# A change to a kernel

A Trainium2 kernel in raw Bass. Each change is traced through the code before it is run; then its result is given, and at the end why.

## The inputs

From the reference program:

~~~python
D_MODEL = 1024
BATCH = 1
SEQ = 256
DEPTH = 2
N_EVEN = (DEPTH + 1) // 2
N_ODD = DEPTH // 2
RMS_EPS = 1e-6
DA_HEADS = 4
DA_HEAD_DIM = 64
DA_V_DIM = 2 * DA_HEAD_DIM
DA_QK_WIDTH = 2 * DA_HEADS * DA_HEAD_DIM
DA_V_WIDTH = DA_HEADS * DA_V_DIM
Q_BLOCK = 128
ROPE_THETA = 500000.0
ROT_DIM = DA_HEAD_DIM // 4
SUBLN_EPS = 1e-5
SC_WIDTH = 512
SC_GROUPS = 8
SC_KERNEL = 3
EVEN_IN_WIDTH = 2 * DA_QK_WIDTH + DA_V_WIDTH + 3 * SC_WIDTH
EVEN_MIX_WIDTH = DA_V_WIDTH + SC_WIDTH
DN_HEADS = 8
DN_HEAD_DIM = 128
DN_WIDTH = DN_HEADS * DN_HEAD_DIM
DN_CONV = 4
DN_CHUNK = 64
ODD_IN_WIDTH = 4 * DN_WIDTH + 2 * DN_HEADS
D_FF = 3584
N_EXPERTS = 8
TOP_K = 2
EXPERT_D_FF = 3584
MOE_BLOCK = 256
PLE_DIM = 256
kernel_name = "hybrid_diffattn_shortconv_gdn_moe_trunk"
~~~

The reference program's inputs, by name, type and shape:

~~~text
x: float32 [1, 256, 1024]
p: float32 [2, 1, 256, 256]
positions: int32 [1, 256]
ln_mix: float32 [2, 1024]
ln_ffn: float32 [2, 1024]
ln_ple: float32 [2, 1024]
ln_final: float32 [1024]
w_in_even: float32 [1, 1024, 3072]
w_out_even: float32 [1, 1024, 1024]
lam_q1: float32 [1, 64]
lam_k1: float32 [1, 64]
lam_q2: float32 [1, 64]
lam_k2: float32 [1, 64]
subln_gain: float32 [1, 128]
conv_w_short: float32 [1, 3, 512]
w_in_odd: float32 [1, 1024, 4112]
conv_w_qkv: float32 [1, 4, 3072]
a_log: float32 [1, 8]
dt_bias: float32 [1, 8]
onorm_gain: float32 [1, 128]
w_out_odd: float32 [1, 1024, 1024]
w1_dense: float32 [1, 1024, 3584]
w3_dense: float32 [1, 1024, 3584]
w2_dense: float32 [1, 3584, 1024]
w_router: float32 [1, 1024, 8]
w1_moe: float32 [1, 8, 1024, 3584]
w3_moe: float32 [1, 8, 1024, 3584]
w2_moe: float32 [1, 8, 3584, 1024]
w_ple_gate: float32 [2, 1024, 1024]
w_ple_proj: float32 [2, 256, 1024]
~~~

## The kernel

This version passes the check below. Parts that the changes do not touch are left out, as marked.

~~~python
import math
from contextlib import ExitStack
import numpy as np
import concourse.bass as bass
from concourse import mybir
F32 = mybir.dt.float32
F32R = mybir.dt.float32r
I32 = mybir.dt.int32
ALU = mybir.AluOpType
ACT = mybir.ActivationFunctionType
AX = mybir.AxisListType.X
P = 128
SEQ = 256
D = 1024
NT = SEQ // P
KC = D // P
RMS_EPS = 1e-6
# ... lines 18 to 22 left out
HALF_ROT = ROT // 2
# ... lines 24 to 26 left out
DN_TAPS = 4
# ... lines 28 to 30 left out
FJ = FF // 512
NE = 8
# ... lines 33 to 37 left out
PER_BLOCK = 6 * FJ
STEPS = 2 * FJ
# ... lines 40 to 45 stand in the diff
ROWS_IN = 16 * 7
SMALL_IN = 16 * 12
LEVELS = 6
HALF = P // 2
C_ID, C_UP, C_ONE, C_IOTA, C_LEV = 0, 128, 256, 384, 512
C_DIAG = C_LEV + LEVELS * HALF
C_BELOW = C_DIAG + HALF
C_FREQ = C_BELOW + P
C_EID = C_FREQ + HALF_ROT
# ... lines 55 to 57 left out
C_TOK = C_S16 + 2 * HEADS_D
# ... lines 59 to 71 left out
for ring in (RAW, SPLIT):
# ... lines 73 to 87 left out
    at = np.arange(HALF)
# ... lines 89 to 107 left out
    order = [(0, 0), (1, 0)]
# ... lines 109 to 113 left out
MOE_ORDER = [(m, s, part) for m, s in up_down_order(STEPS) for part in range(2)]
MOE_AT = {key: i for i, key in enumerate(MOE_ORDER)}
# ... lines 116 to 130 left out
def trunk(nc, a, out):
    ctx = ExitStack()
    with ctx:
        def sb(name, shape, dt=F32):
            return ctx.enter_context(nc.sbuf_tensor(name, shape, dt))
        def sem(name):
            return ctx.enter_context(nc.semaphore(name))
# ... lines 138 to 144 left out
        con = sb("con", [P, C_TOK])
# ... lines 146 to 161 left out
        rstd = sb("rstd", [P, 7, NT])
        eps6 = sb("eps6", [P, 1])
        eps5 = sb("eps5", [P, 3 + NT + 1])
        tok = eps5[:, 3:3 + NT + 1]
# ... lines 166 to 192 left out
        NBC = NE + MAX_OVER + 3
        ps = ctx.enter_context(nc.psum_tensor("ps", [P, 8, 512], F32))
        xs_both = x_both[:, :].rearrange("p (k u s) -> p k u s", k=KC, u=2)
        xs_hi, xs_lo = xs_both[:, :, 0, :], xs_both[:, :, 1, :]
        ident = con[:, C_ID:C_ID + P]
# ... lines 198 to 205 left out
        def over(ap, n):
            return ap.unsqueeze(1).broadcast_to([P, n, ap.shape[-1]])
# ... lines 208 to 216 left out
            def take(self, *dims, dt=F32):
                self.n += 1
                size = int(np.prod(dims))
                v = self.held.enter_context(nc.sbuf_tensor(f"{self.name}{self.n}", [P, size], dt))[:, :]
                if len(dims) == 1:
                    return v
                names = "abcd"[:len(dims)]
                return v.rearrange(f"p ({' '.join(names)}) -> p {' '.join(names)}",
                                   **dict(zip(names[1:], dims[1:])))
# ... lines 226 to 229 left out
        ar = Area("even")
# ... lines 231 to 252 left out
        ar = Area("ff")
# ... lines 254 to 271 left out
        y_hi = ar.take(D, dt=F32R)
        y_lo = ar.take(D, dt=F32R)
# ... lines 274 to 276 left out
        gslot = ar.take(2, 4)
        r_l = ar.take(NT, NE)
        r_gt = ar.take(NT, NE * NE)
        r_eq = ar.take(NT, NE * NE)
        r_rank = ar.take(NT, NE)
        r_m = ar.take(NT, NE)
# ... lines 283 to 295 left out
        posb = ar.take(NT, NBC)
        gateb = ar.take(NT, NBC)
        blk_i = ar.take(16, dt=I32)
# ... lines 299 to 304 stand in the diff
        PADW = DN_TAPS - 1 + SEQ
        upo = ar.take(4, 2, PADW)
# ... lines 307 to 346 left out
        p_in = sem("p_in")
# ... lines 348 to 354 stand in the diff
        qkT_ps, qkT_sb = sem("qkT_ps"), sem("qkT_sb")
# ... lines 356 to 361 left out
        silu_sb, gated_sb, gated_hi, gated_lo = sem("silu_sb"), sem("gated_sb"), sem("gated_hi"), sem("gated_lo")
# ... lines 363 to 370 stand in the diff
        bt_rdy, x1_rdy, x1_ps, x1_sb, p_ps, p_sb, x_ps, x_sb = (sem(x) for x in (
# ... lines 372 to 379 left out
        lg_exp, mk_max, rk_ps, tab_rdy = (sem(x) for x in ("lg_exp", "mk_max", "rk_ps", "tab_rdy"))
        m_sel, m_xg_ps, m_xhi, m_xlo, m_sT_ps, m_sT = (sem(x) for x in (
            "m_sel", "m_xg_ps", "m_xhi", "m_xlo", "m_sT_ps", "m_sT"))
        m_gTps, m_ysb, m_sc, m_add = (sem(x) for x in ("m_gTps", "m_ysb", "m_sc", "m_add"))
        m_hhi, m_hlo, m_y0, m_yhi, m_slot_ps, m_slot = (sem(x) for x in (
            "m_hhi", "m_hlo", "m_y0", "m_yhi", "m_slot_ps", "m_slot"))
# ... lines 386 to 392 stand in the diff
        OPEN_BANK = 7
# ... lines 394 to 397 left out
        G_BANK = (0, 1, 6, 7)
# ... lines 399 to 436 left out
        def _(sp):
# ... lines 438 to 453 left out
            sp.dma_start(h[:, 0, :], x_v[:, 0, :]).then_inc(x_in[0], 16)
            sp.dma_start(h[:, 1, :], x_v[:, 1, :]).then_inc(x_in[1], 16)
            for dst, src in rows_short:
                sp.dma_start(dst, src).then_inc(rows_in, 16)
            sp.dma_start(raw[:, 0, 0:1024].rearrange("p (k n) -> p k n", n=512), static[0][:, 0:2, :]).then_inc(first_in, 16)
            sp.dma_start(raw[:, 0, 1024:PIECE].rearrange("p (k n) -> p k n", n=512), static[0][:, 2:4, :]).then_inc(raw_in[0], 16)
            for n, src in enumerate(static):
                if n == 0:
                    continue
                if n == 4:
                    for dst, at in small:
                        sp.dma_start(dst, at, allow_slow_non_contiguous=True).then_inc(small_in, 16)
                if n >= RAW:
                    sp.wait_ge(lo_rdy, raw_free(n))
                if n == P_PROJ_O:
                    sp.wait_ge(u_ps, 4)
                put(RAW_SLOT[n], src)
            def expert_piece(e, i):
# ... lines 472 to 474 left out
                w = w[:, bass.ds(e, 1)]
                if m < 2:
                    w = w[:, :, 4 * part:4 * part + 4, j * 512:(j + 1) * 512]
# ... lines 478 to 493 stand in the diff
                b = Turn(extra, PLAIN)
                e = [sp.value_load(blk_i[0:1, bass.ds(b * 2 + u, 1)], min_val=0, max_val=NE - 1) for u in range(2)]
                for i in range(PER_PAIR):
                    sp.wait_ge(lo_rdy, b * PER_PAIR + (P_MOE + i - RAW + 1))
                    put(i % RAW, expert_piece(e[MOE_ORDER[i][1] // FJ], i))
            for i, src in enumerate(gate_w[1]):
                sp.wait_ge(lo_rdy, npair * PER_PAIR + (P_MOE + i - RAW + 1))
                put(i % RAW, src)
            out_v = out.rearrange("o (t p) d -> p (o t) d", p=P)
            for t in range(NT):
                sp.wait_ge(act_part, 2 + t + 1)
                sp.dma_start(out_v[:, t, 0:512], hn[:, t, 0:512]).then_inc(out_done, 16)
                sp.wait_ge(dve_part, 3 + t + 1)
                sp.dma_start(out_v[:, t, 512:D], hn[:, t, 512:D]).then_inc(out_done, 16)
            sp.wait_ge(out_done, 32 * NT)
        @block.tensor
        def _(pe):
# ... lines 511 to 517 left out
            def first(norm, k):
# ... lines 519 to 552 left out
            def turn_h(n, half, tiles=(0, 1)):
                for t in tiles:
                    for k in range(4):
                        at = (k % 2) * SEQ + t * P
                        chunk = slice((4 * half + k) * P, (4 * half + k + 1) * P)
# ... lines 558 to 560 left out
            def norm_x(n, tiles=range(NT)):
                for t in tiles:
                    pe.wait_ge(n_hn, NT * n + t + 1)
                    for k in range(KC):
# ... lines 565 to 571 stand in the diff
            norm_x(0, (0,))
            pe.wait_ge(rows_in, ROWS_IN)
            pe.transpose(ps[:, 6, 0:62], rows1[0:62, :], ident[0:62, 0:62])
            pe.transpose(ps[:, 6, 128:224], rows2[0:96, :], ident[0:96, 0:96]).then_inc(st_ps, 1)
# ... lines 576 to 588 left out
            pe.wait_ge(st_sb, 2)
# ... lines 590 to 749 left out
            def proj(n, c, j, t, bank):
                wh, wl = split_of(n, D)
                tok, cut = slice(t * P, (t + 1) * P), slice(j * 512, (j + 1) * 512)
# ... lines 753 to 873 left out
            def scores(t, g):
                bank = side_bank(("at", t, g))
                pe.wait_ge(cv_silu, 12)
                tok = slice(t * P, (t + 1) * P)
# ... lines 878 to 907 left out
            def gram(t):
                pe.wait_ge(d_exp, t + 1)
                pe.wait_ge(cv_silu, 4)
                own = lambda rows, hd, cols: kT[:, hd, t * P + rows.start:t * P + rows.stop]
# ... lines 912 to 1135 left out
            def gather(banks, opening=False):
                for q, bank in enumerate(banks):
                    for c in range(2):
                        for t in range(NT):
                            if opening and q == 0 and c == 0:
                                pe.wait_ge(half_done, 4 + t)
                            chunk = slice((2 * q + c) * P, (2 * q + c + 1) * P)
                            pe.matmul(ps[:, bank, c * SEQ:(c + 1) * SEQ], hn_hi[:, t, chunk], sel[:, t, :],
                                      start=(t == 0), stop=False)
# ... lines 1145 to 1150 stand in the diff
                        pe.wait_ge(m_ysb, b * 4 + (0 - 2 * SENT))
                    for c in range(2):
                        for t in range(NT):
                            chunk, to = slice((2 * q + c) * P, (2 * q + c + 1) * P), slice(c * SEQ, (c + 1) * SEQ)
                            pe.matmul(ps[:, G_OWN[q], to], hn_hi[:, t, chunk], sel[:, t, :], start=(t == 0), stop=False)
                            last = pe.matmul(ps[:, G_OWN[q], to], hn_lo[:, t, chunk], sel[:, t, :],
                                             start=False, stop=(t == NT - 1))
                    last.then_inc(m_xg_ps, 1)
            def slots(bank):
                for u in range(2):
                    for t in range(NT):
                        last = pe.matmul(ps[:, bank, 4 * u:4 * u + 4], sel[:, t, u * P:(u + 1) * P].bitcast(F32),
                                         gsel[:, u, t, :], start=(t == 0), stop=(t == NT - 1))
                last.then_inc(m_slot_ps, 1)
            def scatter(done):
                for half in range(2):
                    pe.wait_ge(m_ysb, done + (half + 1))
                    cut = slice(half * 512, (half + 1) * 512)
                    for t in range(NT):
                        tok = slice(t * P, (t + 1) * P)
# ... lines 1171 to 1176 left out
            pe.wait_ge(m_sel, 1)
            pe.wait_ge(pp_sb, 1)
            slots(4)
            def pair(b, opening, own, following):
# ... lines 1181 to 1197 left out
                def down(s, parts=(0, 1)):
                    for part in parts:
# ... lines 1200 to 1202 left out
                        for half in range(2):
                            for c in range(2):
                                at = (2 * part + c) * P
                                cut = slice(half * 512, (half + 1) * 512)
# ... lines 1207 to 1209 left out
                                               s % FJ == FJ - 1 and part == 1 and c == 1)
                            if s % FJ == FJ - 1 and part == 1 and half == 0:
# ... lines 1212 to 1218 stand in the diff
                    pe.wait_ge(m_slot, b + 1)
                    scatter(b * 4 + (-2 - 2 * SENT))
                up(0, 0)
                up(1, 0)
                if own:
                    pe.wait_ge(m_add, b * 8 + (0 - 4 * SENT))
                    slots_out(0)
                for s in range(STEPS):
                    final = s == STEPS - 1
                    if not final:
                        up(0, s + 1)
                    if not final or following:
                        pe.wait_ge(gated_sb, b * STEPS + (HALF_FJ + s + 1))
                        turn(2 * (s % 2), gated[:, s % 2, :], m_gTps)
# ... lines 1233 to 1241 stand in the diff
                    elif s == FJ:
                        pe.wait_ge(y_rdy, 4 * b + 2)
                    if opening and s == 0:
                        pe.wait_ge(m_slot, 1)
                        pe.wait_ge(pp_sb, 2 * NT)
                    elif s == 0 and not own:
                        pe.wait_ge(y_rdy, 4 * b)
                    if s == STEPS - 2 and not following:
                        down(s, (0,))
                        pe.wait_ge(gated_sb, b * STEPS + (HALF_FJ + STEPS))
                        turn(2 * ((s + 1) % 2), gated[:, (s + 1) % 2, :], m_gTps)
                        down(s, (1,))
                    else:
                        down(s)
# ... lines 1256 to 1265 stand in the diff
                b = Turn(extra, PLAIN)
                pair(b, False, True, False)
# ... lines 1268 to 1295 left out
        def _(act):
            count = [0]
            def link(ins):
                count[0] += 1
                ins.then_inc(act_link, 1)
                act.wait_ge(act_link, count[0])
# ... lines 1302 to 1314 left out
            def norm_std(n, h_wait):
                load_table(ACT.Sqrt)
                for t in range(NT):
                    h_wait(t)
                    link(act.activation(hn[:, t, :], h[:, t, :], ACT.Square, accum_out=ssq[:, n, t:t + 1]))
                    act.activation(std[:, n, t:t + 1], ssq[:, n, t:t + 1], ACT.Sqrt, scale=1.0 / D,
                                   bias=eps6[:, 0:1]).then_inc(n_std, 1)
# ... lines 1322 to 1336 left out
            def half_root(n, t):
                act.wait_ge(ss_eps, NT * (n - 1) + t + 1)
                act.activation(std[:, n, t:t + 1], ssh[:, n - 1, t, 1:2], ACT.Sqrt, scale=1.0 / D,
                               bias=epsh[:, n - 1, t:t + 1]).then_inc(n_std, 1)
# ... lines 1341 to 1347 stand in the diff
                    act.wait_ge(first_in, 16)
                else:
                    act.wait_ge(raw_in[RAW_SLOT[n]], 16)
                cut = slice(part * 2 * 512, (part + 1) * 2 * 512)
                act.activation(w_hi[:, n, cut], raw[:, RAW_SLOT[n], cut], ACT.Copy).then_inc(hi_rdy if part else act_part, 1)
            part_hi(0, 0)
            act.wait_ge(st_ps, 1)
            act.activation(gT[:, :], ps[:, 6, 0:62], ACT.Copy).then_inc(st_sb, 1)
            act.wait_ge(st_sb, 1)
# ... lines 1357 to 1368 left out
            for n in range(2):
                splits(P_QKV_E + 2 * n + 3)
                act.wait_ge(piece_used, P_QKV_E + 2 * n + 2)
                for t in range(NT):
                    act.activation(qk[:, t, n * 512:(n + 1) * 512], ps[:, 4 + 2 * n + t, :], ACT.Copy).then_inc(qkv_sb, 1)
# ... lines 1374 to 1489 left out
            def gate_out(j, t):
                act.activation(sgm[:, t, j * 512:(j + 1) * 512], ps[:, 4 + 2 * j + t, :], ACT.Sigmoid,
                               scale=rstd[:, 2, t:t + 1]).then_inc(sgm_sb, 1)
# ... lines 1493 to 1513 left out
            def small_out(i, width, bank):
                act.wait_ge(small_ps, i + 1)
                act.activation(small_t[i][0:width, :], ps[0:width, bank, :], ACT.Copy).then_inc(small_sb, 1)
# ... lines 1517 to 1519 left out
            act.activation(yexp[:, :, :], yneg[:, :, :], ACT.Exp)
# ... lines 1521 to 1527 stand in the diff
                act.wait_ge(cv_silu, i + 1)
# ... lines 1529 to 1531 left out
            def l2_out(u):
# ... lines 1533 to 1535 left out
                act.activation(s4[:, :], ps[:, 2 + SIDE_AT["l2", u] % 2, 0:SEQ], ACT.Copy).then_inc(l2_sb, 1)
            def tap(i):
                act.wait_ge(q_pad, i + 1)
# ... lines 1539 to 1542 left out
            def silu_conv(i):
                act.wait_ge(cv_done, i + 1)
                ch = 2 * QKV_ORDER[i]
                act.activation(qkvT[:, ch:ch + 2, :], qkvT[:, ch:ch + 2, :], ACT.Silu).then_inc(cv_silu, 1)
            def silu_z(j):
                act.wait_ge(piece_used, P_Z + 2 * j + 2)
                for t in range(NT):
                    act.activation(zs[:, t, j * 512:(j + 1) * 512], ps[:, t, :], ACT.Silu,
                                   scale=rstd[:, 3, t:t + 1]).then_inc(z_sb, 1)
# ... lines 1552 to 1696 left out
            def pair(b, opening, own, following):
# ... lines 1698 to 1704 left out
                def silu_of(s):
# ... lines 1706 to 1709 left out
                    act.activation(sil[:, s % 2, :], ps[:, 2 * (s % 2), :], ACT.Silu,
                                   scale=gslot[:, u, 1:2]).then_inc(silu_sb, 1)
                def slots_in(u):
                    act.wait_ge(m_sT_ps, b * 2 + (u + 1 - SENT))
                    act.activation(selT, ps[:, 6, 0:SEQ], ACT.Copy).then_inc(m_sT, 1)
                def y_first(u):
                    i = MOE_AT[2, u * FJ + FJ - 1, 1]
                    act.wait_ge(m_sT, b * 2 + (u + 1 - SENT))
                    for half in range(2):
# ... lines 1719 to 1722 left out
                        act.activation(y_hi[:, half * 512:(half + 1) * 512], ps[:, 4 + half, :], ACT.Copy,
                                       scale=gslot[:, u, 0:1]).then_inc(m_yhi, 1)
                def y_sum(u):
                    n = 2 * b + u
                    i = MOE_AT[2, u * FJ + FJ - 1, 1]
                    if n >= 2:
                        act.wait_ge(y_sent, 16 * (n - 1))
                    for half in range(2):
# ... lines 1731 to 1733 left out
                            act.wait_ge(piece_used, b * PER_PAIR + (P_MOE + i + 1))
                        act.activation(y_out[:, n % 2, half * 512:(half + 1) * 512], ps[:, 4 + half, :], ACT.Copy,
# ... lines 1736 to 1750 stand in the diff
                    tokens_hi(b * 4, G_OWN)
                if opening:
# ... lines 1753 to 1755 left out
                pieces(MOE_AT[1, 0, 1] + 2)
                if own:
                    slots_in(0)
                for s in range(STEPS):
# ... lines 1760 to 1772 left out
                    act.wait_ge(m_gTps, b * STEPS + (s + 1))
                    act.activation(g_hi[:, s % 2, :], ps[:, 2 * (s % 2), :], ACT.Copy).then_inc(gated_hi, 1)
# ... lines 1775 to 1779 left out
                else:
                    pieces(PER_PAIR)
# ... lines 1782 to 1788 stand in the diff
                b = Turn(extra, PLAIN)
                pair(b, False, True, False)
            def gate_piece(i):
# ... lines 1792 to 1794 left out
                act.activation(w_hi[:, i, :] if i < SPLIT else last_hi, raw[:, i % RAW, :], ACT.Copy).then_inc(hi_rdy, 1)
# ... lines 1796 to 1808 left out
            for n, (t, j) in enumerate(((0, 0), (1, 0), (0, 1))):
                act.wait_ge(gt_ps, n + 2)
                act.activation(sil[:, n % 2, :], ps[:, GATE_BANK[t][j], :], ACT.Sigmoid,
                               scale=rstd[:, 5, t:t + 1]).then_inc(sgm_sb, 1)
# ... lines 1813 to 1827 left out
            act.activation(std[:, 6, 1:2], ssq[:, 6, 1:2], ACT.Sqrt, scale=1.0 / D, bias=epsh[:, 5, 1:2]).then_inc(n_std, 1)
            for t in range(NT):
                act.wait_ge(rs_rdy, 5 * NT + t + 1)
                act.activation(hn[:, t, 0:512], hn[:, t, 0:512], ACT.Copy, scale=rstd[:, 6, t:t + 1]).then_inc(act_part, 1)
        @block.gpsimd
        def _(pool):
# ... lines 1834 to 1839 left out
            for i in range(3):
                pool.wait_ge(cv_silu, i + 1)
# ... lines 1842 to 1844 left out
            for t in range(NT):
                pool.wait_ge(lt_sb, t + 1)
                pool.tensor_tensor(bt[:, t, :].rearrange("p (h s) -> p h s", s=HALF),
                                   LT[:, t, :].rearrange("p (h s) -> p h s", s=HALF), over(level_mask(0), HEADS_D),
                                   ALU.mult).then_inc(bt_rdy, 1)
            for t in range(NT):
                for g in range(2):
                    pool.wait_ge(side_sb, SIDE_AT["at", t, g])
                    part = AT[:, t, 4 * g:4 * g + 4, :]
# ... lines 1854 to 1865 stand in the diff
                pool.indirect_dma_start(rows_sum, bass.IndirectOffsetOnAxis(slot_row[:, n:n + 1], 0), y_out[:, n % 2, :], None,
# ... lines 1867 to 1873 stand in the diff
            def link(ins):
                count[0] += 1
                ins.then_inc(dve_link, 1)
                dve.wait_ge(dve_link, count[0])
            def split(n, slot, hi_count):
                dve.wait_ge(hi_rdy, hi_count)
                dve.tensor_tensor(w_lo[:, n % SPLIT, :], raw[:, slot, :],
                                  w_hi[:, n % SPLIT, :].bitcast(F32), ALU.subtract).then_inc(lo_rdy, 1)
            ahead = [0]
            def splits(upto):
                while ahead[0] <= upto:
                    n = ahead[0]
                    split(n, RAW_SLOT[n], n + 1)
# ... lines 1887 to 1893 stand in the diff
                    link(dve.reciprocal(rstd[:, n, t:t + 1], std[:, n, t:t + 1]))
                    dve.tensor_scalar(hn[:, t, :], h[:, t, :], rstd[:, n, t:t + 1], None, ALU.mult).then_inc(n_hn, 1)
            def norm_lo(n, chunks=range(KC), hi=xs_hi, lo=xs_lo, pair=True):
                for k in chunks:
                    if pair:
                        dve.wait_ge(n_hi, KC * n + 2 * (k // 2) + 2)
                    dve.scalar_tensor_tensor(lo[:, x_at(n, k), :], norm_ps(n, k),
                                             gT[:, GAIN_AT[n] + k:GAIN_AT[n] + k + 1], hi[:, x_at(n, k), :].bitcast(F32),
                                             ALU.mult, ALU.subtract).then_inc(n_lo, 1)
            def half_eps(n, t):
                dve.wait_ge(ss_first, NT * (n - 1) + t + 1)
                dve.tensor_scalar(epsh[:, n - 1, t:t + 1], ssh[:, n - 1, t, 0:1], 1.0 / D, RMS_EPS,
                                  ALU.mult, ALU.add).then_inc(ss_eps, 1)
            def half_rstd(n, t):
                dve.wait_ge(n_std, NT * n + t + 1)
                dve.reciprocal(rstd[:, n, t:t + 1], std[:, n, t:t + 1]).then_inc(rs_rdy, 1)
            norm_hn(0)
            def part_lo(n, part):
# ... lines 1912 to 1916 left out
                dve.tensor_tensor(w_lo[:, n, cut], raw[:, RAW_SLOT[n], cut], w_hi[:, n, cut].bitcast(F32),
                                  ALU.subtract).then_inc(lo_rdy if part else dve_part, 1)
# ... lines 1919 to 2138 left out
            gate_in(1, 1)
            norm_lo(3, range(4, 8))
# ... lines 2141 to 2147 stand in the diff
                last = dve.tensor_scalar(ba[:, t, :], ps[:, 7, t * 16:(t + 1) * 16], rstd[:, 3, t:t + 1], None, ALU.mult)
            link(last)
            link(dve.tensor_tensor(ba[:, :, 8:16], ba[:, :, 8:16], over(dtb[:, :], NT), ALU.add))
# ... lines 2151 to 2156 left out
            dve.scalar_tensor_tensor(gdec[:, :, :], gdec[:, :, :], -1.0, over(ealog[:, :], NT), ALU.mult, ALU.mult).then_inc(neg_g, 1)
            def conv(i):
# ... lines 2159 to 2167 left out
                last.then_inc(cv_done, 1)
# ... lines 2169 to 2415 left out
            def select(b, sent=False):
                for t in range(NT):
                    select_rows(b, t)
                if sent:
                    select_tokens(b)
                select_gates(b).then_inc(m_sel, 1)
# ... lines 2422 to 2429 stand in the diff
                    dve.wait_ge(m_xhi, done + (q + 1))
                    for c in range(2):
                        k = 2 * q + c
                        last = dve.scalar_tensor_tensor(xg_lo[:, k, :], ps[:, bank, c * SEQ:(c + 1) * SEQ],
                                                        gT[:, GAIN_AT[4] + k:GAIN_AT[4] + k + 1],
                                                        xg_hi[:, k, :].bitcast(F32), ALU.mult, ALU.subtract)
# ... lines 2436 to 2438 left out
            for t in range(NT):
                other, own = over(r_l[:, t, :], NE), along(r_l[:, t, :], NE)
# ... lines 2441 to 2446 left out
            dve.tensor_scalar(r_m, r_rank, 1.5, None, ALU.is_lt).then_inc(mk_max, 1)
            dve.wait_ge(rs_rdy, 4 * NT)
            dve.scalar_tensor_tensor(r_nmx, r_mx, -1.0, rstd[:, 4, :], ALU.mult, ALU.mult).then_inc(mk_max, 1)
# ... lines 2450 to 2465 left out
            dve.tensor_copy(gsel[:, :, :, 1], over(rstd[:, 4, :], 2))
            link(dve.tensor_tensor(gateb[:, :, 0:NE], r_e, along(r_rs, NE), ALU.mult))
            dve.wait_ge(dve_link, count[0])
            select_tokens(0)
            select_gates(0).then_inc(m_sel, 1)
# ... lines 2471 to 2476 stand in the diff
                    link(dve.tensor_tensor(w3, con[:, C_LOW:C_LOW + NE * NE].rearrange("p (e f) -> p e f", e=NE),
                                           over(r_ov, NE), ALU.mult))
                    link(dve.tensor_reduce(r_ord, w3, AX, ALU.add))
                if part == 1:
                    for i in range(MAX_OVER):
                        last = dve.tensor_scalar(r_sl[:, i, :], r_ord, float(i), None, ALU.is_equal)
                    link(last)
                    link(dve.tensor_tensor(r_sl, r_sl, over(r_ov, MAX_OVER), ALU.mult))
                if part == 2:
                    for t in range(NT):
                        last = dve.tensor_tensor(r_t[:, t], r_sl, over(r_im[:, t, :], MAX_OVER), ALU.mult)
                    link(last)
                    link(dve.tensor_reduce(posb[:, :, NE:NE + MAX_OVER], r_t, AX, ALU.add))
                if part == 3:
                    for t in range(NT):
                        last = dve.tensor_tensor(r_t[:, t], r_sl, over(gateb[:, t, 0:NE], MAX_OVER), ALU.mult)
                    dve.tensor_scalar(posb[:, :, NE:NE + MAX_OVER], posb[:, :, NE:NE + MAX_OVER], -1.0 - P, None, ALU.add)
                    link(last)
                    link(dve.tensor_reduce(gateb[:, :, NE:NE + MAX_OVER], r_t, AX, ALU.add))
                if part == 4:
                    dve.tensor_reduce(blk_f[:, 14:15], r_ov, AX, ALU.add)
                    link(dve.tensor_tensor(r_sl, r_sl, over(con[:, C_EID:C_EID + NE], MAX_OVER), ALU.mult))
                    dve.tensor_reduce(blk_f[:, NE:NE + MAX_OVER], r_sl, AX, ALU.add)
                    link(dve.tensor_copy(blk_f[:, 0:NE], con[:, C_EID:C_EID + NE]))
                if part == 5:
                    link(dve.tensor_scalar(blk_f[:, 15:16], blk_f[:, 14:15], 0.5, float(NE // 2 - PLAIN), ALU.is_gt, ALU.add))
                    link(dve.tensor_scalar(blk_f[:, 14:15], blk_f[:, 14:15], 2.5, None, ALU.is_gt))
                    link(dve.tensor_tensor(blk_f[:, 15:16], blk_f[:, 15:16], blk_f[:, 14:15], ALU.add))
                    dve.tensor_copy(blk_i[:, :], blk_f).then_inc(tab_rdy, 1)
# ... lines 2506 to 2510 left out
            def pair(b, opening, own, following):
# ... lines 2512 to 2516 left out
                def y_second(u):
                    for half in range(2):
                        cut = slice(half * 512, (half + 1) * 512)
                        dve.wait_ge(m_yhi, b * 4 + (2 * u + half + 1 - 2 * SENT))
                        dve.scalar_tensor_tensor(y_lo[:, cut], ps[:, 4 + half, :], gslot[:, u, 0:1],
                                                 y_hi[:, cut].bitcast(F32), ALU.mult, ALU.subtract).then_inc(m_ysb, 1)
                if own:
# ... lines 2524 to 2530 stand in the diff
                for s in range(STEPS):
                    i = MOE_AT[1, s, 1]
                    pieces(i + 2)
                    dve.wait_ge(piece_used, b * PER_PAIR + (P_MOE + i + 1))
                    dve.wait_ge(silu_sb, b * STEPS + (HALF_FJ + s + 1))
                    dve.tensor_tensor(gated[:, s % 2, :], sil[:, s % 2, :], ps[:, 2 * (s % 2) + 1, :],
                                      ALU.mult).then_inc(gated_sb, 1)
                    if s == FJ:
                        pieces(MOE_AT[2, s - 1, 1] + 2)
# ... lines 2540 to 2547 stand in the diff
                    if s + 1 < STEPS:
                        pieces(MOE_AT[0, s + 1, 1] + 2)
                    else:
                        pieces(MOE_AT[2, s, 1 if following else 0])
# ... lines 2552 to 2559 stand in the diff
                if following:
                    tokens_lo(b * 4 + 4)
                    pieces(PER_PAIR + 2)
                else:
                    pieces(PER_PAIR)
# ... lines 2565 to 2571 stand in the diff
                b = Turn(extra, PLAIN)
                pair(b, False, True, False)
            def gate_piece(i):
                dve.wait_ge(hi_rdy, npair * PER_PAIR + (P_MOE + i + 1))
                hi, lo = (w_hi[:, i, :], w_lo[:, i, :]) if i < SPLIT else (last_hi, last_lo)
                dve.tensor_tensor(lo, raw[:, i % RAW, :], hi.bitcast(F32), ALU.subtract).then_inc(lo_rdy, 1)
# ... lines 2578 to 2635 left out
~~~

## The check

Each version is built for the chip and then run in the instruction-level simulator with its race detector on. The run must end, and the outputs must be finite and agree with the reference within bounds. A version can fail by a data race, a semaphore race, a deadlock, NaN or inf, wrong values, a read of memory that it has not written, or a refusal by the build. The simulator fills memory that was never written with NaN and refuses most reads of bytes that still belong to an earlier tile.

## Change 1, to the kernel above

~~~diff
--- before.py
+++ after.py
@@ -40,6 +40,7 @@
 PER_PAIR = 2 * PER_BLOCK
 PLAIN = NE // 2 - 1
 SENT = 2 * PLAIN - 1
+SORTED = 2 * PLAIN - 2
 PLE = 256
 NEG = -1.0e30
 TWO_PI = (6.28125, 0.0019350051879882812, 2 * math.pi - 6.28125 - 0.0019350051879882812)
@@ -299,6 +300,12 @@
         slot_row = ar.take(SENT + 1, dt=I32)
         y_out = ar.take(2, D)
         rows_sum = nc.dram_tensor("rows_sum", (3 * P, D), F32).ap()
+        place = ar.take(NT, 2, dt=I32)
+        card = ar.take(2, NT, 4)
+        slot_card = ar.take(2, 4)
+        x_rows = (y_hi.bitcast(F32), y_lo.bitcast(F32))
+        rows_x = nc.dram_tensor("rows_x", (SORTED * P + SEQ, D), F32).ap()
+        cards = nc.dram_tensor("cards", (SORTED * P + SEQ, 4), F32).ap()
         ar.close()
         ar = Area("odd")
         qkvT = ar.take(QKV_CHUNKS, SEQ)
@@ -348,7 +355,7 @@
         dve_link, act_link = sem("dve_link"), sem("act_link")
         h_ready = sem("h_ready")
         n_std, n_hn, n_ps, n_hi, n_lo = (sem(x) for x in ("n_std", "n_hn", "n_ps", "n_hi", "n_lo"))
-        eps_set, st_ps, st_sb = sem("eps_set"), sem("st_ps"), sem("st_sb")
+        const_set, st_ps, st_sb = sem("const_set"), sem("st_ps"), sem("st_sb")
         ang_lam, cs_lam = sem("ang_lam"), sem("cs_lam")
         qkv_sb, v_sb, c_sb, xb_used, rope_done, mix_conv = (sem(x) for x in (
             "qkv_sb", "v_sb", "c_sb", "xb_used", "rope_done", "mix_conv"))
@@ -363,8 +370,8 @@
         pT_ps, pT_hi, pT_lo, sgm_sb = sem("pT_ps"), sem("pT_hi"), sem("pT_lo"), sem("sgm_sb")
         small_ps, smallT_ps = sem("small_ps"), sem("smallT_ps")
         neg_g, exp_ln, cum_ps, cum_sb, dcy_nk = (sem(x) for x in ("neg_g", "exp_ln", "cum_ps", "cum_sb", "dcy_nk"))
-        q_pad, cv_done, cv_silu, z_sb, pad_zero = (sem(x) for x in (
-            "q_pad", "cv_done", "cv_silu", "z_sb", "pad_zero"))
+        q_pad, cv_done, cv_silu, z_sb, card_set = (sem(x) for x in (
+            "q_pad", "cv_done", "cv_silu", "z_sb", "card_set"))
         l2_sq, c_rdy, side_ps, side_sb = (sem(x) for x in ("l2_sq", "c_rdy", "side_ps", "side_sb"))
         gm_rdy, rc_ps, d_exp, lt_ps, lt_sb, at_rdy = (sem(x) for x in (
             "gm_rdy", "rc_ps", "d_exp", "lt_ps", "lt_sb", "at_rdy"))
@@ -386,7 +393,8 @@
         half_done, ss_first, ss_eps, rs_rdy, small_sb, pp_sb, gt_ps = (sem(x) for x in (
             "half_done", "ss_first", "ss_eps", "rs_rdy", "small_sb", "pp_sb", "gt_ps"))
         act_part, dve_part = sem("act_part"), sem("dve_part")
-        sum_in, y_rdy, row_rdy, y_sent, h_back = (sem(x) for x in ("sum_in", "y_rdy", "row_rdy", "y_sent", "h_back"))
+        rows_out, y_rdy, row_rdy, y_sent, rows_back = (sem(x) for x in ("rows_out", "y_rdy", "row_rdy", "y_sent", "rows_back"))
+        ROWS_OUT = 48 + 32 + 16 * SORTED + 16 * 2 * 2 * NT
         first_in = sem("first_in")
         H_AT = {1: (2, 3, 4), 2: (6, 7, 8), 3: (10, 11, 12), 4: (15, 16), 6: (19, 20)}
         H_MOE = (3, 4)
@@ -478,16 +486,28 @@
                 else:
                     w = w[:, :, 4 * j + 2 * part:4 * j + 2 * part + 2, :]
                 return w.rearrange("p o k n -> p (o k) n")
+            def sorted_rows(b):
+                sp.wait_ge(rows_out, ROWS_OUT)
+                sp.wait_ge(m_slot, b)
+                sp.wait_ge(m_xg_ps, 4 * b)
+                for u in range(2):
+                    at = slice((2 * b - 2 + u) * P, (2 * b - 1 + u) * P)
+                    sp.dma_start(x_rows[u], rows_x[at, :]).then_inc(rows_back, 16)
+                    sp.dma_start(slot_card[:, u, :], cards[at, :]).then_inc(rows_back, 16)
             for i in range(PER_PAIR):
+                if i == MOE_AT[0, STEPS - 2, 0]:
+                    sorted_rows(1)
                 sp.wait_ge(lo_rdy, raw_free(P_MOE + i) if i < RAW else P_MOE + i - RAW + 1)
                 if i == RAW_ODD:
                     sp.wait_ge(od_sb, 4)
                 put(i % RAW, expert_piece(MOE_ORDER[i][1] // FJ, i))
             for b in range(1, PLAIN):
                 for i in range(PER_PAIR):
+                    if b + 1 < PLAIN and i == MOE_AT[0, STEPS - 2, 0]:
+                        sorted_rows(b + 1)
                     sp.wait_ge(lo_rdy, b * PER_PAIR + (P_MOE + i - RAW + 1))
                     put(i % RAW, expert_piece(2 * b + MOE_ORDER[i][1] // FJ, i))
-            sp.wait_ge(tab_rdy, 1)
+            sp.wait_ge(tab_rdy, 2)
             extras = sp.value_load(blk_i[0:1, 15:16], min_val=NE // 2 - PLAIN, max_val=(NE + MAX_OVER + 1) // 2 - PLAIN)
             npair = Turn(extras, PLAIN)
             with sp.Fori(0, extras) as extra:
@@ -565,7 +585,7 @@
                         last = pe.transpose(norm_ps(n, k)[:, t * P:(t + 1) * P], hn[:, t, k * P:(k + 1) * P], ident)
                         if t == NT - 1 and k % 2:
                             last.then_inc(n_ps, 1)
-            pe.wait_ge(eps_set, 1)
+            pe.wait_ge(const_set, 1)
             for i in range(16):
                 pe.matmul(ps[:, 7, 0:P], eps6[:, 0:1].broadcast_to([P, P]), eps6[:, 0:1].broadcast_to([P, P]), start=True, stop=True)
             pe.wait_ge(id_in, 16)
@@ -1145,6 +1165,14 @@
                             last = pe.matmul(ps[:, bank, c * SEQ:(c + 1) * SEQ], hn_lo[:, t, chunk], sel[:, t, :],
                                              start=False, stop=(t == NT - 1))
                     last.then_inc(m_xg_ps, 1)
+            def turn_rows(b):
+                pe.wait_ge(rows_back, 64 * b)
+                for q, bank in enumerate(G_BANK):
+                    for c in range(2):
+                        for u in range(2):
+                            chunk = slice((2 * q + c) * P, (2 * q + c + 1) * P)
+                            last = pe.transpose(ps[:, bank, c * SEQ + u * P:c * SEQ + (u + 1) * P], x_rows[u][:, chunk], ident)
+                    last.then_inc(m_xg_ps, 1)
             def gather_own(b):
                 for q in range(4):
                     if q == 2:
@@ -1212,7 +1240,7 @@
                                 last.then_inc(m_y0, 1)
                         last.then_inc(piece_used, 1)
                 if own:
-                    pe.wait_ge(m_sel, b + 1)
+                    pe.wait_ge(m_sel, b + (3 - PLAIN))
                     pe.wait_ge(m_sT, b * 2 + (0 - SENT))
                     slots(3)
                     gather_own(b)
@@ -1233,9 +1261,7 @@
                     if not final:
                         up(1, s + 1)
                     elif following:
-                        pe.wait_ge(m_sel, b + 2)
-                        gather(G_BANK)
-                        slots(3)
+                        turn_rows(b + 1)
                     pe.wait_ge(gated_lo, b * STEPS + (HALF_FJ + s + 1))
                     if s == FJ and own:
                         scatter(b * 4 + (0 - 2 * SENT))
@@ -1256,10 +1282,11 @@
                     if s == FJ and own:
                         pe.wait_ge(m_add, b * 8 + (4 - 4 * SENT))
                     if s == FJ and not following:
+                        pe.wait_ge(m_sel, b + (3 - PLAIN))
                         slots_out(1)
             for b in range(PLAIN):
                 pair(b, b == 0, False, b < PLAIN - 1)
-            pe.wait_ge(tab_rdy, 1)
+            pe.wait_ge(tab_rdy, 2)
             extras = pe.value_load(blk_i[0:1, 15:16], min_val=NE // 2 - PLAIN, max_val=(NE + MAX_OVER + 1) // 2 - PLAIN)
             npair = Turn(extras, PLAIN)
             with pe.Fori(0, extras) as extra:
@@ -1341,7 +1368,7 @@
             act.dma_start(con[:, 0:P], a["con"][:, 0:P]).then_inc(id_in, 16)
             for dst, src in rows_ln:
                 act.dma_start(dst, src).then_inc(rows_in, 16)
-            act.wait_ge(eps_set, 1)
+            act.wait_ge(const_set, 1)
             norm_std(0, lambda t: act.wait_ge(x_in[t], 16))
             def part_hi(n, part):
                 if n == 0 and part == 0:
@@ -1521,7 +1548,7 @@
             act.activation(ealog[:, :], alog[:, :], ACT.Exp).then_inc(exp_ln, 1)
             act.wait_ge(exp_ln, 1)
             act.activation(yln[:, :, :], yexp[:, :, 8:16], ACT.Ln, bias=1.0).then_inc(exp_ln, 1)
-            act.wait_ge(pad_zero, 1)
+            act.wait_ge(const_set, 2)
             def square(i):
                 if i >= 10:
                     act.wait_ge(l2_ps, 3)
@@ -1736,15 +1763,20 @@
                                        scale=gslot[:, u, 0:1]).then_inc(y_rdy, 1)
                 if own:
                     pieces(1)
-                act.wait_ge(m_slot_ps, b + 1)
+                if own:
+                    act.wait_ge(m_slot_ps, b + (2 - PLAIN))
+                elif opening:
+                    act.wait_ge(m_slot_ps, 1)
+                else:
+                    act.wait_ge(rows_back, 64 * b)
                 if own:
                     act.wait_ge(m_ysb, b * 4 + (0 - 2 * SENT))
                     act.wait_ge(row_rdy, PLAIN)
                 elif not opening:
                     act.wait_ge(row_rdy, b)
                     act.wait_ge(y_rdy, 4 * b)
-                link_slot = act.activation(gslot, ps[:, 4 if opening else 3, 0:8].rearrange("p (u k) -> p u k", u=2),
-                                           ACT.Copy)
+                of_slots = ps[:, 4 if opening else 3, 0:8].rearrange("p (u k) -> p u k", u=2)
+                link_slot = act.activation(gslot, of_slots if own or opening else slot_card, ACT.Copy)
                 link_slot.then_inc(m_slot, 1)
                 act.wait_ge(m_slot, b + 1)
                 if own:
@@ -1782,7 +1814,7 @@
                     y_first(1)
             for b in range(PLAIN):
                 pair(b, b == 0, False, b < PLAIN - 1)
-            act.wait_ge(tab_rdy, 1)
+            act.wait_ge(tab_rdy, 2)
             extras = act.value_load(blk_i[0:1, 15:16], min_val=NE // 2 - PLAIN, max_val=(NE + MAX_OVER + 1) // 2 - PLAIN)
             npair = Turn(extras, PLAIN)
             with act.Fori(0, extras) as extra:
@@ -1854,12 +1886,27 @@
                     pool.tensor_tensor(part, part, over(upper, 4), ALU.mult).then_inc(at_rdy, 1)
             pool.wait_ge(h_ready, H_AT[4][1])
             for t in range(NT):
-                pool.dma_start(rows_sum[t * P:(t + 1) * P, :], h[:, t, :]).then_inc(sum_in, 16)
-            pool.dma_start(rows_sum[NT * P:(NT + 1) * P, :], h[:, 0, :]).then_inc(sum_in, 16)
+                pool.dma_start(rows_sum[t * P:(t + 1) * P, :], h[:, t, :]).then_inc(rows_out, 16)
+            pool.dma_start(rows_sum[NT * P:(NT + 1) * P, :], h[:, 0, :]).then_inc(rows_out, 16)
+            for n in range(2):
+                pool.dma_start(rows_x[n * 2 * P:(n + 1) * 2 * P, :].rearrange("(t p) d -> p t d", p=P), h[:, :, :]).then_inc(rows_out, 16)
+            pool.memset(slot_card, 0.0).then_inc(card_set, 1)
+            pool.wait_ge(card_set, 1)
+            pool.tensor_copy(slot_card[:, 0, 2:3], tok[:, NT:NT + 1]).then_inc(card_set, 1)
+            pool.wait_ge(card_set, 2)
+            for n in range(SORTED):
+                pool.dma_start(cards[n * P:(n + 1) * P, :], slot_card[:, 0, :]).then_inc(rows_out, 16)
+            pool.wait_ge(rows_out, 48 + 32 + 16 * SORTED)
+            pool.wait_ge(tab_rdy, 1)
+            for k in range(2):
+                for t in range(NT):
+                    to = bass.IndirectOffsetOnAxis(place[:, t, k:k + 1], 0)
+                    pool.indirect_dma_start(rows_x, to, h[:, t, :], None).then_inc(rows_out, 16)
+                    pool.indirect_dma_start(cards, to, card[:, k, t, :], None).then_inc(rows_out, 16)
             for n in range(SENT):
                 pool.wait_ge(row_rdy, n // 2 + 1)
                 if n == 0:
-                    pool.wait_ge(sum_in, 48)
+                    pool.wait_ge(rows_out, ROWS_OUT)
                 else:
                     pool.wait_ge(y_sent, 16 * n)
                 pool.wait_ge(y_rdy, 2 * n + 2)
@@ -1867,7 +1914,7 @@
                                         compute_op=ALU.add).then_inc(y_sent, 16)
             pool.wait_ge(y_sent, 16 * SENT)
             for t in range(NT):
-                pool.dma_start(h[:, t, :], rows_sum[t * P:(t + 1) * P, :]).then_inc(h_back, 16)
+                pool.dma_start(h[:, t, :], rows_sum[t * P:(t + 1) * P, :]).then_inc(rows_back, 16)
         @block.vector
         def _(dve):
             count = [0]
@@ -1887,7 +1934,7 @@
                     ahead[0] += 1
             dve.memset(eps5[:, 0:3], SUBLN_EPS)
             dve.memset(upad[:, :, 0:SC_TAPS - 1], 0.0)
-            dve.memset(eps6[:, :], RMS_EPS).then_inc(eps_set, 1)
+            dve.memset(eps6[:, :], RMS_EPS).then_inc(const_set, 1)
             def norm_hn(n, tiles=range(NT)):
                 for t in tiles:
                     dve.wait_ge(n_std, NT * n + t + 1)
@@ -2141,7 +2188,7 @@
             for t in range(NT):
                 half_rstd(3, t)
             splits(P_QKV_O + 2)
-            dve.memset(upo[:, :, :, 0:DN_TAPS - 1], 0.0).then_inc(pad_zero, 1)
+            dve.memset(upo[:, :, :, 0:DN_TAPS - 1], 0.0).then_inc(const_set, 1)
             dve.wait_ge(smallT_ps, 1)
             dve.wait_ge(rs_rdy, 3 * NT)
             for t in range(NT):
@@ -2422,8 +2469,11 @@
             def slot_rows(b):
                 dve.wait_ge(m_slot, b + 1)
                 for u in range(2):
-                    last = dve.tensor_scalar(slot_row[:, 2 * b + u:2 * b + u + 1], gslot[:, u, 2:3],
-                                             tok[:, NT:NT + 1], None, ALU.add)
+                    at = slot_row[:, 2 * b + u:2 * b + u + 1]
+                    if b == 0:
+                        last = dve.tensor_scalar(at, gslot[:, u, 2:3], tok[:, NT:NT + 1], None, ALU.add)
+                    else:
+                        last = dve.tensor_copy(at, gslot[:, u, 2:3])
                 last.then_inc(row_rdy, 1)
             def tokens_lo(done, banks=G_BANK):
                 for q, bank in enumerate(banks):
@@ -2471,6 +2521,40 @@
             splits(P_MOE + 1)
             tokens_lo(0, G_FIRST)
             splits(P_MOE + 2)
+            own = slice(2, 2 + SORTED)
+            work = r_gt.rearrange("p t (i e) -> p i t e", e=NE)
+            fits, first, second, at_row = work[:, 0, :, own], work[:, 1], work[:, 2], work[:, 3, :, own]
+            ranked = (first, second)
+            def places(part):
+                if part == 0:
+                    dve.tensor_scalar(first, r_rank, 0.5, None, ALU.is_lt)
+                    dve.tensor_scalar(fits, posb[:, :, own], P - 0.5, None, ALU.is_lt)
+                    link(dve.scalar_tensor_tensor(at_row, over(con[:, C_EID + 2:C_EID + 2 + SORTED], NT), float(P),
+                                                  posb[:, :, own], ALU.mult, ALU.add))
+                    for t in range(NT):
+                        last = dve.tensor_scalar(at_row[:, t], at_row[:, t], tok[:, t:t + 1], float(-SEQ - SEQ - SORTED * P),
+                                                 ALU.subtract, ALU.add)
+                    link(last)
+                if part == 1:
+                    dve.tensor_tensor(second, r_m, first, ALU.subtract)
+                    link(dve.tensor_tensor(at_row, at_row, fits, ALU.mult))
+                    for k in range(2):
+                        dve.tensor_tensor(work[:, 4 + k, :, own], at_row, ranked[k][:, :, own], ALU.mult)
+                        last = dve.tensor_tensor(work[:, 6 + k], gateb[:, :, 0:NE], ranked[k], ALU.mult)
+                    link(last)
+                if part == 2:
+                    dve.memset(card[:, :, :, 3], 0.0)
+                    for k in range(2):
+                        dve.tensor_reduce(work[:, 0, :, k], work[:, 4 + k, :, own], AX, ALU.add)
+                        dve.tensor_reduce(card[:, k, :, 0], work[:, 6 + k], AX, ALU.add)
+                        dve.tensor_copy(card[:, k, :, 1], rstd[:, 4, :])
+                        last = dve.tensor_scalar(card[:, k, :, 2], tok[:, 0:NT], float(SEQ), None, ALU.add)
+                    link(last)
+                if part == 3:
+                    for t in range(NT):
+                        last = dve.tensor_scalar(place[:, t, :], work[:, 0, t, 0:2], tok[:, t:t + 1], float(SEQ + SORTED * P),
+                                                 ALU.add, ALU.add)
+                    last.then_inc(tab_rdy, 1)
             def tables(part):
                 if part == 0:
                     w3 = r_w.rearrange("p (e f) -> p e f", e=NE)
@@ -2524,7 +2608,7 @@
                     tokens_lo(b * 4, G_OWN)
                 pieces(3)
                 if own:
-                    dve.wait_ge(h_back, 32)
+                    dve.wait_ge(rows_back, 64 * (PLAIN - 1) + 32)
                     adds(b * 8 + (-4 - 4 * SENT))
                 else:
                     slot_rows(b)
@@ -2540,8 +2624,9 @@
                         if own:
                             y_second(0)
                     if s == FJ + 2 and following:
-                        dve.wait_ge(m_slot_ps, b + 1)
-                        select(b + 1, True)
+                        if b == PLAIN - 2:
+                            dve.wait_ge(m_slot_ps, 1)
+                            select(b + 1)
                     elif s == FJ + 2:
                         dve.wait_ge(m_sT_ps, b * 2 + (2 - SENT))
                         select(b + 1)
@@ -2552,8 +2637,10 @@
                     dve.wait_ge(gated_hi, b * STEPS + (HALF_FJ + s + 1))
                     dve.tensor_tensor(g_lo[:, s % 2, :], ps[:, 2 * (s % 2), :], g_hi[:, s % 2, :].bitcast(F32),
                                       ALU.subtract).then_inc(gated_lo, 1)
-                    if opening and s < 6:
-                        tables(s)
+                    if opening and s < 4:
+                        places(s)
+                    elif opening and s < 10:
+                        tables(s - 4)
                     if s == FJ and own:
                         pieces(MOE_AT[2, s, 1])
                         adds(b * 8 + (0 - 4 * SENT))
@@ -2565,7 +2652,7 @@
                     y_second(1)
             for b in range(PLAIN):
                 pair(b, b == 0, False, b < PLAIN - 1)
-            dve.wait_ge(tab_rdy, 1)
+            dve.wait_ge(tab_rdy, 2)
             extras = dve.value_load(blk_i[0:1, 15:16], min_val=NE // 2 - PLAIN, max_val=(NE + MAX_OVER + 1) // 2 - PLAIN)
             npair = Turn(extras, PLAIN)
             with dve.Fori(0, extras) as extra:
~~~

### Trace

1. Hunks in order.
- `SORTED = 4` (PLAIN 3, SENT 5, FJ 7, STEPS 14).
- New tiles `place`, `card`, `slot_card`; `x_rows` are F32 views of `y_hi`, `y_lo`; DRAM `rows_x` (768×1024) and `cards` (768×4).
- `eps_set` and `pad_zero` merge into `const_set`; `card_set` is new; `sum_in` becomes `rows_out`, `h_back` becomes `rows_back`; `ROWS_OUT`.
- SP: `sorted_rows` loads `x_rows` and `slot_card`; `tab_rdy` waits go to 2 on SP, PE, ACT, DVE.
- PE: `turn_rows` transposes into banks 0, 1, 6, 7 in place of `gather(G_BANK)` and `slots(3)`; `m_sel` waits change.
- ACT: `const_set` 1 and 2; `gslot` from `slot_card` for b = 1, 2; `m_slot_ps` counts.
- Pool: fills `rows_x` and `cards`, scatters by `place`.
- DVE: `slot_rows`, `places(0..3)`, under `following` `select(b + 1)` only at b = 1, `tables` moved to s = 4..9, `rows_back` 160.

2. `const_set`. DVE increments at the `eps6` memset (1) and the `upo` memset (2), on one engine; waits are 1 and 2. Each value has one meaning.

3. `rows_out`. ROWS_OUT = 48 + 32 + 64 + 128 = 272. Pool issues 3 + 2 + 4 plain DMAs (144), waits `48 + 32 + 16 * SORTED` = 144, then 8 scatters give 272. Both waits are full totals. The 144 wait also puts the fills before the scatters to the same rows.

4. `tab_rdy`. `places(3)` at s = 3 gives 1, `tables(5)` at s = 9 gives 2. Pool's wait on 1 covers `place`; `card` was written before `link(last)` in part 2. The loop bounds wait on 2, which covers `blk_i`.

5. Scatter indices. With `tok[:, t]` taken as token − 256 (the old `slot_row` adds `tok[:, NT]`, `card[..., 2]` adds SEQ), a token that does not fit gets `tok + 768` = 512 + token, rows 512..767. A fitting token gets e·128 + pos − tok − 1024 + tok + 768 = (e − 2)·128 + pos, rows 0..511. Both ranks of one token can name the same spare row 512 + token: k = 0 and k = 1 are separate DMAs with no wait between them, so two writes to `rows_x[512 + token]` and `cards[512 + token]` are in flight together. A token whose two experts both lie in {0, 1, 6, 7} is near certain among 256. The data written to `rows_x` is identical; `card[:, 0]` and `card[:, 1]` differ, and nobody reads rows 512 and above (`at` reaches 511 at b = 2). The Trainium skill, "DMA: Bandwidth & Descriptors", says two DMAs through one queue are not ordered. This is an unordered write pair in DRAM. Independently, a detector that tracks whole destinations would see four unordered scatters per tensor.

6. The DVE chain in `places`. Part 0 writes `first`, `fits` unlinked, then links on later instructions; part 1 reads them after two links. Part 1: `second` is followed by the linked `at_row` multiply, so it is covered by in-order completion. Part 2 writes `work[:, 0, :, k]` over `fits`, last read before two links. Part 3 reads after `link(last)`. `r_gt` is reused after the ranking; `tables` prints no use of it, though `r_w` and `r_t` definitions are left out. Part 3 ends without a link, and `tables(0)` touches other names.

7. `rows_back`. `sorted_rows(1)` gives 64, `sorted_rows(2)` gives 128, Pool's two reloads give 160. Can batch 2 increments meet the wait on 64? SP waits `m_slot >= 2` first, which ACT raises after `rows_back >= 64`, and `m_xg_ps >= 8`, raised by `turn_rows(1)` after PE's wait. Pool's reloads follow `y_sent >= 80`, which needs `y_rdy >= 10` from pair 2, after both waits on 128. The counts are unambiguous.

8. `slot_card`. Pool memsets, copies `tok[:, NT]` into column 2, and its four DMAs read it before 144. SP overwrites after 272. For b = 2, `m_slot >= 2` shows ACT's pair-1 copy has finished. Every byte ACT reads comes from rows 0..511, filled by Pool. An empty slot carries `tok[:, NT]`, as the old formula gave for a zero `gslot` column.

9. `x_rows` against `y_hi`, `y_lo`. The read by `turn_rows(1)` ends at `m_xg_ps` 8, awaited before the b = 2 load. `y_first(1)` writes `y_hi` after `m_sT`, late in pair 2, following `turn_rows(2)` on PE. Those orders hold. The tiles are allocated `dt=F32R` and feed `scatter` as matmul operands; they now also receive an SP DMA through an F32 view. Source and view are both F32, so no cast is asked of HWDGE as written. Whether the build objects to a non-rounding producer of an F32R tile, the Trainium skill does not say.

10. What `turn_rows` transposes. Pool scatters `h[:, t, :]`; the old gather used `hn_hi + hn_lo`, and `gsel[..., 1]` holds `rstd[:, 4]` applied at `silu_of`, so the gathered rows were unnormalised `h`. `card[..., 1]` carries the same `rstd`. Column `c * SEQ + u * P` matches the `sel` layout.

11. `h` reads by Pool. The scatters read `h` and finish by 272; Pool waits for 272 at n = 0 before the reload of `h`. DVE's `adds` follow 160.

12. `m_sel`. Increments: row selection and gates before pair 0 (the printed one plus waits of `gather` left out); the old wait `b + 2` at b = 0 and `b + 1` at b = 3 imply: opening gives 1, selects 1, 2 give 2, 3, select 3 gives 4. New: opening 1, `select(2)` in pair 1 gives 2, `select(3)` in pair 2 gives 3. Own b = 3 waits 3: correct. The new wait at `s == FJ and not following`: b = 2 waits 2, met by `select(2)`; b = 3 waits 3. PE has no earlier `m_sel` wait before `slots_out(1)`, so this replaces the removed one.

13. `m_slot_ps`. Opening 1, own b = 3 gives 2 = 3 + (2 − 3). `select(2)` rewrites `sel`, last read by the opening gather and `slots(4)`; `m_slot_ps >= 1` and `m_xhi` cover them.

14. Banks in `turn_rows`. The removed `m_sel >= b + 2` was raised at s = 9, well before s = 13; the bank 0, 1 guards are `gated_sb` and the weight waits, which remain. Banks 6, 7 are idle in pairs 0, 1 after the opening.

15. Deadlock? `sorted_rows(1)` sits before piece `MOE_AT[0, 12, 0]` and needs `tab_rdy` 1 at s = 3, reachable without later pieces. `sorted_rows(2)` needs events from the start of pair 1. No cycle.

16. Weighing. Counts, indices and banks close. Open: the unordered scatters of step 5, which overlap on spare rows on every schedule, and the F32R destination of step 9, which rests on unknown build behaviour. The printed lines show the first, so a DRAM write race is forecast.

Verdict before the run: it fails with a data race (chance of passing: 40 in 100).

### Result

The version failed with a data race.

~~~text
RaceCondition: Single-core race (core 0)
WRITE(rows_x) without proper synchronization with prior op WRITE(rows_x) that updates rows_out to 160, but this WRITE only waited on rows_out >= 144. Both are SDMA packets (numbered per (queue, engine) ring, over the whole run, in the order their producers registered them): prior is packet #9 on SWDGE queue 0 (qPoolDynamic) engine 0; current is packet #13 on SWDGE queue 0 (qPoolDynamic) engine 0: same ring (engine 0), but no packet from #9 up to (not including) #13 carries DMB or WB, and a bit on the later packet itself orders nothing before it. Remedy: DMB or WB on the earlier packet (or one  [cut]
Prior Instruction I-13536 :  PL DMACopy out=[dt.float32@rows_x_set:[[1024, 768], [1, 1024]]] in=[dt.float32@h_set:[[2048, 128], [1, 1024]], dt.int32@ff41_set:[[4, 128], [1, 1]], R[Pool_last_index_13534]] queue=qPoolDynamic mode=Copy oob_is_err=True cce_op=AluOpType.bypass single_packet=False ant_dge_precooked=False  update:S[rows_out]+=16
Current Instruction I-13548 :  PL DMACopy out=[dt.float32@rows_x_set:[[1024, 768], [1, 1024]]] in=[dt.float32@h_set:[[2048, 128], [1, 1024]], dt.int32@ff41_set+1:[[4, 128], [1, 1]], R[Pool_last_index_13546]] queue=qPoolDynamic mode=Copy oob_is_err=True cce_op=AluOpType.bypass single_packet=False ant_dge_precooked=False  update:S[rows_out]+=16
~~~

## Trying a fix

Step 5 found this. The message's pair is the `rows_x` scatters at t = 0: packet #9 with k = 0 (`rows_out` to 160) and packet #13 with k = 1 (index offset +1), issued after only 144. The `cards` scatters share the slip, so every k = 1 scatter needs `rows_out` at 208 first.

~~~diff
--- before.py
+++ after.py
@@ -1900,4 +1900,5 @@
             pool.wait_ge(tab_rdy, 1)
             for k in range(2):
+                pool.wait_ge(rows_out, 48 + 32 + 16 * SORTED + k * 32 * NT)
                 for t in range(NT):
                     to = bass.IndirectOffsetOnAxis(place[:, t, k:k + 1], 0)
~~~

The wait is 144 for k = 0 and 208 for k = 1, each the full total issued so far, so both first-rank tiles have landed before any second-rank write. Within one k the tokens, and so the rows, differ. `ROWS_OUT` stays 272, and the new wait depends only on DMAs already issued, so it adds no deadlock. The remaining risk is a fault the race hid: the F32 load into the F32R tiles, the values from `places`, or left-out uses of `r_gt`. Chance of passing: 77 in 100.

The patched version stopped with an error in the simulator.

~~~text
RuntimeError: Attempt to update semaphore #254 rows_back in software dma but it must start at 0 and instead its value is 128
~~~

### A second try, on top of the first

The race report of the first try is gone; a fault that it hid now shows. The message names `rows_back`, raised by a software DMA while it stands at 128, though such a semaphore must start at 0. The 128 is SP's: `sorted_rows(1)` and `sorted_rows(2)` each issue four loads at 16, two into `x_rows` and two into `slot_card`. Pool's two reloads of `h` then raise the same semaphore for the first time from Pool's queue. The change set this off by merging `h_back` into `rows_back`. Pool's reloads need a semaphore that only Pool's DMAs raise. `rows_out` is one: it starts at 0, and all its increments come from Pool. It spares a new semaphore. The reloads take it from 272 to 304, so DVE must wait for `ROWS_OUT + 32` instead of `64 * (PLAIN - 1) + 32` on `rows_back`.

~~~diff
--- before.py
+++ after.py
@@ -1916,5 +1916,5 @@
             pool.wait_ge(y_sent, 16 * SENT)
             for t in range(NT):
-                pool.dma_start(h[:, t, :], rows_sum[t * P:(t + 1) * P, :]).then_inc(rows_back, 16)
+                pool.dma_start(h[:, t, :], rows_sum[t * P:(t + 1) * P, :]).then_inc(rows_out, 16)
         @block.vector
         def _(dve):
@@ -2610,5 +2610,5 @@
                 pieces(3)
                 if own:
-                    dve.wait_ge(rows_back, 64 * (PLAIN - 1) + 32)
+                    dve.wait_ge(rows_out, ROWS_OUT + 32)
                     adds(b * 8 + (-4 - 4 * SENT))
                 else:
~~~

Each semaphore now has one kind of producer: SP's loads raise `rows_back` to 128, and Pool's DMAs raise `rows_out` to 304. The reloads follow Pool's own wait on 272, so they cannot fill in for an unfinished scatter, and the older waits on 144, 208 and 272 keep their meaning. The 304 is the full total, so DVE's `adds` see all of `h`. The run got as far as the reloads; the extra pairs and the final values remain untested. Chance of passing: 86 in 100.

The patched version passed the check.

The pass confirms both patches together: the k = 1 scatters wait for 208, and `rows_back` is left to SP. This cures both faults and keeps the change's design. The k = 0 and k = 1 scatters no longer overlap, and the merge of `h_back` into `rows_back` is undone in effect, without a new semaphore. No run tested the second patch alone, and the patched version was not run on a chip. The race report that the second try speaks of came from the run before the first patch, not from the first try's run.

## Why change 1 failed

The rule for the scatters is that a shared ring does not order a write after an earlier write, and nothing is ordered across engines. The Trainium skill, "DMA: Bandwidth & Descriptors", leaves only the completion semaphore, at its full count, to order two DMAs. Before the change there was no `rows_x` and no scatter into it, so no two DMAs could meet on a spare row of it.

The second fault falls under the same page's rule that a semaphore for DMA is dedicated and must be 0 at its first DMA use. Here the simulator applied it to the first use by software DMA. Before the change, `h_back` was raised by Pool's two reloads alone, and SP had no loads that shared it.

On a chip the outputs of the scatter race would likely be unharmed (not run): both writes to `rows_x` carry the same `h` row, and `sorted_rows` reads only rows 0..511, so for that race the checker alone objects.

The trace in hindsight. The forecast was right, and step 5 decided it. Two statements are false, without effect on the verdict. Step 12 says that PE has no earlier `m_sel` wait before `slots_out(1)`, but `pe.wait_ge(m_sel, 1)` stands before the first pair, and for b = 3 the wait under `if own:` comes first; for b = 2 the new wait is the first one that covers `select(2)`. Step 6 says that part 2 writes `work[:, 0, :, k]` over `fits`, but `fits` is `work[:, 0, :, own]`, columns 2 to 5, and k is 0 or 1, so the two do not overlap. Step 7 added up `rows_back` correctly, but it did not ask which kind of DMA raised it, and so missed the fault that the race hid. Step 5 took `tok[:, t]` as token − 256, and step 12 inferred the `m_sel` counts, both from left-out lines; step 6 rested on the left-out `r_w` and `r_t`. The pass of the patched version is consistent with all three, and it settles the doubt in step 9: the build and the simulator accept the DMA into `x_rows`.

To carry over. When two DMAs can write the same bytes, as indirect scatters do whose indices can name the same row, a spare row for dropped tokens included, check that the later one waits for the full completion count of the earlier one, since sharing a queue does not order them. When semaphores are merged, check also that software DMAs do not share one with another producer that has already raised it.
